# A change to a kernel

A Trainium2 kernel in raw Bass for eight cores. Each change is traced through the code before it is run; then its result is given, and at the end why.

## The inputs

From the reference program:

~~~python
D_MODEL = 1024
BATCH = 8
SEQ = 2048
DEPTH = 1
GRID_W = 64
CTX_LEN = 256
D_CONV = 512
CONV_K = 3
MLA_HEADS = 8
QK_NOPE = 64
QK_ROPE = 32
V_DIM = 64
D_MLA = MLA_HEADS * V_DIM
Q_LORA = 256
KV_LORA = 128
ROPE_THETA = 10000.0
Q_BLOCK = 128
N_BRANCH = 2
LN_EPS = 1e-5
RMS_EPS = 1e-6
DEEPNORM_ALPHA = (2.0 * DEPTH) ** 0.25
DEEPNORM_BETA = (8.0 * DEPTH) ** -0.25
N_IN = 4 * D_CONV + Q_LORA + KV_LORA + QK_ROPE + D_MLA + N_BRANCH * D_MODEL
def setup_inputs(seed: int = 0) -> dict:
    key = jax.random.key(seed)
    ks = jax.random.split(key, 20)
    f32 = jnp.float32
    def nrm(k, shape, s):
        return jax.random.normal(k, shape, f32) * s
    L = DEPTH
    return {
        "x": nrm(ks[0], (BATCH, SEQ, D_MODEL), 1.0),
        "c": nrm(ks[1], (BATCH, D_MODEL), 1.0),
        "ctx": nrm(ks[2], (BATCH, CTX_LEN, D_MODEL), 1.0),
        "c_ctx": nrm(ks[3], (D_MODEL,), 1.0),
        "w_ada": nrm(ks[4], (L, D_MODEL, 3 * D_MODEL), 0.5 * D_MODEL ** -0.5),
        "b_ada": nrm(ks[5], (L, 3 * D_MODEL), 0.01),
        "w_in": nrm(ks[6], (L, D_MODEL, N_IN), D_MODEL ** -0.5),
        "conv_w": nrm(ks[7], (L, CONV_K, D_CONV), CONV_K ** -0.5),
        "q_norm_g": 1.0 + nrm(ks[8], (L, Q_LORA), 0.02),
        "w_uq": nrm(ks[9], (L, Q_LORA, MLA_HEADS * (QK_NOPE + QK_ROPE)), Q_LORA ** -0.5),
        "kv_norm_g": 1.0 + nrm(ks[10], (L, KV_LORA), 0.02),
        "w_ukv": nrm(ks[11], (L, KV_LORA, MLA_HEADS * (QK_NOPE + V_DIM)), KV_LORA ** -0.5),
        "w_out_conv": nrm(ks[12], (L, D_CONV, D_MODEL), DEEPNORM_BETA * D_CONV ** -0.5),
        "w_out_mla": nrm(ks[13], (L, D_MLA, D_MODEL), DEEPNORM_BETA * D_MLA ** -0.5),
        "w_o": nrm(ks[14], (L, D_MODEL, D_MODEL), DEEPNORM_BETA * D_MODEL ** -0.5),
        "ln_g": 1.0 + nrm(ks[15], (L, D_MODEL), 0.02),
        "ln_b": nrm(ks[16], (L, D_MODEL), 0.01),
    }
~~~

## The kernel

This version passes the check below. Parts that the changes do not touch are left out, as marked.

~~~python
import numpy as np
import concourse.bass as bass
import concourse.mybir as mybir
from concourse.bass_utils import run_bass_kernel_spmd
F32 = mybir.dt.float32
BF16 = mybir.dt.bfloat16
AF = mybir.ActivationFunctionType
ALU = mybir.AluOpType
D = 1024
NTOK = 2048
NCTX = 256
NKEY = NTOK + NCTX
LN_EPS = 1e-5
RMS_EPS = 1e-6
# ... lines 15 to 30 stand in the diff
    if _p >= 2:
        UPS.append(("sq", _p - 1, 0))
    if _p < 5:
        UPS.append(("sk", _p, 0))
    UPS += [("v", _p - 1, kt) for kt in range(KCH[_p - 1][2], KCH[_p - 1][2] + KCH[_p - 1][3])]
    if _p in (2, 3):
        UPS += [("q", 1, h) for h in range(4 * _p - 8, 4 * _p - 4)]
UP_AT = {key: r for r, key in enumerate(UPS)}
SUMS = [(w, ci) for w, ci, _ in UPS if w in ("sk", "sq")]
# ... lines 40 to 47 left out
KB = 1024
def build_program():
# ... lines 50 to 69 left out
    sp, act, pool, pe, dve = nc.sync, nc.scalar, nc.gpsimd, nc.tensor, nc.vector
    sem = nc.alloc_semaphore
    def sb(name, at, shape, dt):
        return nc.alloc_sbuf_tensor_at(name, list(shape), dt, offset=SBUF0 + at)
# ... lines 74 to 81 left out
    s_hxd = sem("hx_by_dve")
    s_hxp = sem("hx_by_pool")
    s_wst = [sem("landed_wst%d" % i) for i in range(3)]
    s_wca = sem("w_cast_by_act")
# ... lines 86 to 92 stand in the diff
    s_vmm = sem("values_product")
    s_uqmm = sem("queries_product")
    s_sq = sem("squares_by_act")
    s_ln = sem("logs_by_act")
    s_rs = sem("rstd_by_act")
    s_kte = sem("even_keys_by_act")
    s_kto = sem("odd_keys_by_dve")
    s_vt = sem("values_by_act")
# ... lines 101 to 105 left out
    s_uqe = sem("queries_by_dve")
    s_krl = [sem("landed_krot%d" % i) for i in range(4)]
    s_gmm = sem("gate_product")
    s_gacc = sem("gate_terms_by_dve")
    s_gbc = sem("gate_by_act")
    s_onesf = sem("fp32_ones")
# ... lines 112 to 118 stand in the diff
    s_d1d = sem("d1_by_dve")
    s_gtmm = sem("gates_product")
    s_brmm = sem("branches_product")
    s_sig = sem("gates_by_act")
# ... lines 123 to 134 left out
    P = [nc.alloc_psum_tensor("pb%d" % i, [128, 1024], F32) for i in range(4)]
    def bank(i):
        return P[i // 2][:, (i % 2) * 512:(i % 2 + 1) * 512]
    ident = sb("ident", 0, [128, 128], F32)
    ones_bf = sb("ones_bf", 512, [128, 128], BF16)
    small = sb("small_sb", 768, [128, 64], F32)
    cs = sb("cs", KB, [128, 8, 32], F32)
    mod = sb("mod", 2 * KB, [128, 32], F32)
    consts = sb("consts", 2 * KB + 128, [128, 8], F32)
    gate_bc = sb("gate_bc", 4 * KB, [128, D], F32)
    hxT = sb("hxT", 8 * KB, [128, 8, NTOK], BF16)
    attT = sb("attT", 40 * KB, [128, 4, NTOK], BF16)
    wst = [sb("wst%d" % i, (56 + 4 * i) * KB, [128, D], F32) for i in range(3)]
    wbf = [sb("wbf%d" % i, (68 + 2 * i) * KB, [128, D], BF16) for i in range(5)]
# ... lines 149 to 158 stand in the diff
            return s_gacc, k + 1 if what == "g" else 9
        by_act = [w == "u" or w == "w" and w_by_act(i) for w, i in STREAM[:u + 1] if w not in ("g", "b")]
        return (s_wca, sum(by_act)) if by_act[-1] else (s_wcp, len(by_act) - sum(by_act))
    def w_cast_count(k):
        return stream_free_count(STREAM_AT["w", k])
    def u_cast_count(i):
        return stream_free_count(STREAM_AT["u", i])
# ... lines 166 to 172 stand in the diff
            return wblk_d[k]
        if what == "u":
            return wukv_d if k == 0 else wuq_d[(k - 1) * 128:k * 128, :]
# ... lines 176 to 184 left out
    def stream_dma(u):
        if u >= 3:
            sp.wait_ge(*stream_free_count(u - 3))
        dst = wst[u % 3][0:1, :] if STREAM[u][0] == "b" else wst[u % 3][:]
        sp.dma_start(out=dst, in_=stream_src(u)).then_inc(s_wst[u % 3], 16)
    def w_cast(k):
        e = act if w_by_act(k) else pool
        u = STREAM_AT["w", k]
        e.wait_ge(s_wst[u % 3], 16 * (u // 3 + 1))
        if k >= 5:
            e.wait_ge(*w_used_count(k - 5))
        if w_by_act(k):
            act.copy(out=wbf[k % 5][:], in_=wst[u % 3][:]).then_inc(s_wca, 1)
        else:
            pool.tensor_copy(out=wbf[k % 5][:], in_=wst[u % 3][:]).then_inc(s_wcp, 1)
# ... lines 200 to 212 left out
    cqn = sb("cqn", 185 * KB, [128, 2, NTOK], BF16)
    wuq_bf = sb("wuq_bf", 193 * KB, [128, 2, 1024], BF16)
    tabq = [sb("tabq%d" % i, (197 + 4 * i) * KB, [128, 1024], F32) for i in range(2)]
    modrow = t1
# ... lines 217 to 224 stand in the diff
        return 1 + 2 * n + hf
    def hx_counts(ci, kc):
        if ci == 0:
            return s_hxd, kc + 1
        if ci == 1:
            return (s_hxd, 8 + kc // 2 + 1) if kc % 2 == 0 else (s_hxp, kc // 2 + 1)
        return s_hxp, 4 + 8 * (ci - 2) + kc + 1
    def hx_cols(kc, s):
        at = (kc % 4) * 8 + (kc // 4) * 2 + s
        return mod[:, at:at + 1], mod[:, at + 4:at + 5]
# ... lines 235 to 238 left out
    def up_bank(key):
        return bank(4 + UP_AT[key] % 4)
    def up_mm_count(key):
        what, ci, i = key
        if what in ("sk", "sq"):
# ... lines 244 to 249 left out
    def sync_0():
        sp.dma_start(out=small[:], in_=small_d).then_inc(s_small, 16)
        for kc in range(8):
            sp.dma_start(out=wa[kc][:], in_=wada_d[kc * 128:(kc + 1) * 128, 0:2048]).then_inc(s_wa[kc], 16)
        stream_dma(0)
        stream_dma(1)
        sp.dma_start(out=xst[0][:].rearrange("p k t -> p (k t)"),
                     in_=ctxT_d.rearrange("p k t -> p (k t)")).then_inc(s_xst[0], 16)
# ... lines 258 to 270 left out
        def krot_dma(ci):
            k0, W = KCH[ci][0:2]
# ... lines 273 to 276 left out
            src = krot[ci % 2][64:128, :W].unsqueeze(1).to_broadcast([64, 4, W])
# ... lines 278 to 304 left out
    def gpsimd_0():
        pool.memset(cs[:], 0.0).then_inc(s_pool_const, 1)
# ... lines 307 to 313 left out
        pool.memset(ones_bf[:], 1.0).then_inc(s_pool_const, 1)
# ... lines 315 to 321 left out
        def modulate(n, kc):
            u = x_use(n, kc // 4)
            shift, scale = hx_cols(kc, 0)
            pool.wait_ge(s_xst[u % 3], 16 * (u // 3 + 1))
            pool.tensor_scalar(out=hxT[:, kc, n * 512:(n + 1) * 512], in0=xst[u % 3][:, kc % 4, :], scalar1=scale,
                               scalar2=shift, op0=ALU.mult, op1=ALU.add).then_inc(s_hxp, 1)
        def rotary(ci):
            pool.wait_ge(s_hxp, 8 * ci if ci < 4 else 28)
# ... lines 330 to 333 left out
            pool.tensor_tensor(out=krot[ci % 2][64:128, :], in0=t1[64:128, :], in1=t2[64:128, :],
                               op=ALU.add).then_inc(s_krot, 1)
            pool.wait_ge(s_krot, ci)
# ... lines 337 to 345 stand in the diff
            rotary(n)
            for kc in range(4, 8):
                modulate(n, kc)
        rotary(4)
    def scalar_0():
# ... lines 351 to 353 left out
        act.activation(out=cs[:, :, 0:2], in_=small[:, 0:16].rearrange("p (k s) -> p k s", s=2),
# ... lines 355 to 359 left out
        def scale_up(i):
            u = STREAM_AT["u", i]
            dst, g = (wukv_bf[:], gkv_sb) if i == 0 else (wuq_bf[:, i - 1, :], gq_sb[:, i - 1:i])
            act.wait_ge(s_wst[u % 3], 16 * (u // 3 + 1))
            act.activation(out=dst, in_=wst[u % 3][:], func=AF.Copy, scale=g).then_inc(s_wca, 1)
        scale_up(0)
        def square(ci, what, dst, src):
            act.wait_ge(s_px, px_count(ci, what if what == 0 else what + 1))
            act.activation(out=dst, in_=src, func=AF.Square).then_inc(s_sq, 1)
        def rstd(what, ci, dst, width):
# ... lines 370 to 375 left out
            act.activation(out=dst, in_=up_bank((what, ci, 0))[:, :dst.shape[1]], func=AF.Ln, bias=consts[:, 0:1],
                           scale=1.0 / width).then_inc(s_ln, 1)
            act.wait_ge(s_ln, i + 1)
            act.activation(out=dst, in_=dst, func=AF.Exp, scale=-0.5).then_inc(s_rs, 1)
        def even_keys(ci):
            k0, W = KCH[ci][0:2]
            for c in range(4):
                act.wait_ge(s_ktmm, 4 * ci + c + 1)
                act.copy(out=kT[0:64, 2 * c, k0:k0 + W], in_=up_bank(("k", ci, c))[0:64, :W]).then_inc(s_kte, 1)
# ... lines 385 to 393 stand in the diff
                act.wait_ge(*up_mm_count(("sk", ci - 1, 0)))
            square(ci, 0, sqk[:, :W], bank(0)[:, :W])
        def square_queries(ci, h):
            if ci >= 2:
                act.wait_ge(*up_mm_count(("sq", ci - 1, 0)))
            square(ci, 1 + h, sqq[:, h, :], bank(2 + h))
        square_keys(0)
        rstd("sk", 0, rsk[:, :NCTX], 128.0)
        w_cast(2)
        w_cast(3)
# ... lines 404 to 411 left out
        for ci in range(2, 5):
# ... lines 413 to 422 left out
    def tensor_0():
        pe.wait_ge(s_cs, 1)
        for kc in range(8):
            pe.wait_ge(s_wa[kc], 16)
            for j in range(4):
                ins = pe.matmul(bank(7)[32 * j:32 * j + 32, :], lhsT=cs[:, kc, :], rhs=wa[kc][:, j * 512:(j + 1) * 512],
# ... lines 429 to 432 left out
        for b in range(4):
            ins = pe.transpose(bank(6)[:, b * 128:(b + 1) * 128], modrow[:, b * 128:(b + 1) * 128], ident[:])
        ins.then_inc(s_modtp, 1)
        def compressed(ci, what):
            W = KCH[ci][1]
# ... lines 438 to 447 left out
            for kc in range(8):
# ... lines 449 to 451 left out
                ins = pe.matmul(bank(what)[:, :W], lhsT=wbf[what][:, kc * 128:(kc + 1) * 128], rhs=rhs, start=(kc == 0),
# ... lines 453 to 468 left out
        def sum_keys(ci):
            W = KCH[ci][1]
# ... lines 471 to 481 left out
        def keys(ci):
            W = KCH[ci][1]
# ... lines 484 to 516 left out
        for ci in range(2, 5):
# ... lines 518 to 530 left out
    def vector_0():
# ... lines 532 to 544 left out
        for kc in range(8):
            shift, scale = hx_cols(kc, 1)
# ... lines 547 to 549 left out
        for kc in range(0, 8, 2):
            u = x_use(0, kc // 4)
            shift, scale = hx_cols(kc, 0)
# ... lines 553 to 555 left out
        def norm_keys(ci):
            W = KCH[ci][1]
# ... lines 558 to 565 left out
        def odd_keys(ci):
            k0, W = KCH[ci][0:2]
            for c in range(4):
                dve.wait_ge(s_ktmm, 4 * ci + c + 1)
                dve.tensor_copy(out=kT[64:128, 2 * c + 1, k0:k0 + W],
                                in_=up_bank(("k", ci, c))[64:128, :W]).then_inc(s_kto, 1)
        def rotary_terms(ci):
            n = ci - 1
            dve.wait_ge(s_px, px_count(ci, 1))
# ... lines 575 to 577 left out
            dve.tensor_tensor(out=t1[64:128, :], in0=bank(1)[64:128, :], in1=tabk[64:128, n, :],
                              op=ALU.mult).then_inc(s_t12, 1)
            dve.tensor_tensor(out=t2[64:128, :], in0=bank(1)[0:64, :], in1=tabk[0:64, n, :],
                              op=ALU.mult).then_inc(s_t12, 1)
        def queries(heads):
            dve.wait_ge(s_pool_const, 11)
            dve.wait_ge(s_tq[0], 32)
            for h in heads:
                dve.wait_ge(s_uqmm, h + 1)
                dve.tensor_tensor(out=qT[:, 0, h, :], in0=up_bank(("q", 1, h)), in1=tab_q(0, h),
                                  op=ALU.mult).then_inc(s_uqe, 1)
        dve.wait_ge(s_px, 2)
        dve.tensor_copy(out=krot[0][64:128, 0:NCTX], in_=bank(1)[64:128, 0:NCTX]).then_inc(s_krc, 1)
# ... lines 591 to 594 left out
        for ci in range(2, 5):
# ... lines 596 to 599 left out
            if ci < 4:
                queries(range(4 * ci - 8, 4 * ci - 4))
        odd_keys(4)
# ... lines 603 to 738 stand in the diff
                            start=(kc == 0), stop=(kc == 7))
# ... lines 740 to 752 stand in the diff
    def sync_2():
        for u in range(PRE_D1, len(STREAM)):
# ... lines 755 to 819 stand in the diff
                dve.wait_ge(s_d1d, base + 4 + t)
                dve.scalar_tensor_tensor(out=v[:], in0=u[:, t:NTOK + t], scalar=convw_sb[:, 3 * j + t:3 * j + t + 1],
# ... lines 822 to 839 stand in the diff
    sgl = [sb("sgl%d" % i, (178 + 2 * i) * KB, [128, 512], F32) for i in range(2)]
    rr = [sb("rr%d" % i, (182 + 4 * i) * KB, [128, D], F32) for i in range(4)]
    lnb = sb("lnb", 198 * KB, [128, D], F32)
    st6 = [sb("st6_%d" % i, 202 * KB + 64 * i, [128, 12], F32) for i in range(4)]
    mv = [sb("mv%d" % i, 202 * KB + 256 + 32 * i, [128, 4], F32) for i in range(4)]
    lng, xs2 = gate_bc, wst
    def yd(t, step):
        return 6 * t + step if t < 12 else 72 + 4 * (t - 12) + step
    USES, FIRST = [], {}
    for what, m in UNITS:
        FIRST[what, m] = len(USES)
# ... lines 851 to 853 left out
            USES += [(s_yd, yd(m, 1))] * 2
    def gbank(m, t):
        return dbank(FIRST["G", m] + t)
# ... lines 857 to 863 stand in the diff
        sp.dma_start(out=lng[:], in_=lng_d.partition_broadcast(128)).then_inc(s_lnc[0], 16)
        sp.dma_start(out=lnb[:], in_=lnb_d.partition_broadcast(128)).then_inc(s_lnc[1], 16)
        for t in range(3):
            sp.dma_start(out=xs2[t][:], in_=x_d[t * 128:(t + 1) * 128, :]).then_inc(s_xs2[t], 16)
        for t in range(16):
            if t + 3 < 16:
                sp.wait_ge(s_yd, yd(t, 1))
                sp.dma_start(out=xs2[t % 3][:], in_=x_d[(t + 3) * 128:(t + 4) * 128, :]).then_inc(s_xs2[t % 3], 16)
            if t < 15:
                if t < 14:
                    sp.wait_ge(s_yp, 2 * t + 2 if t < 12 else 24 + t - 11)
                else:
                    sp.wait_ge(s_yz, 4)
                sp.dma_start(out=out_d[t * 128:(t + 1) * 128, :], in_=rr[t % 4][:]).then_inc(s_out[t % 4], 16)
        for hf in range(2):
            sp.wait_ge(s_yz, 6 + 2 * hf)
            sp.dma_start(out=out_d[15 * 128:16 * 128, hf * 512:(hf + 1) * 512],
                         in_=rr[3][:, hf * 512:(hf + 1) * 512]).then_inc(s_out[3], 16)
        for s in range(4):
            sp.wait_ge(s_out[s], 64 if s < 3 else 80)
    def gpsimd_3():
        pool.wait_ge(s_lnc[1], 16)
        for t in range(12):
# ... lines 887 to 890 left out
            pool.tensor_tensor(out=rr[s][:], in0=rr[s][:], in1=lnb[:], op=ALU.add).then_inc(s_yp, 1)
        for t in range(12, 14):
            pool.wait_ge(s_yz, t - 11)
            pool.tensor_tensor(out=rr[t % 4][:], in0=rr[t % 4][:], in1=lnb[:], op=ALU.add).then_inc(s_yp, 1)
    def norm_tile(t):
        act.wait_ge(s_yp, 2 * t + 1)
        act.wait_ge(s_yd, 6 * t + 6)
        act.activation(out=rr[t % 4][:], in_=rr[t % 4][:], func=AF.Identity,
                       scale=mv[t % 4][:, 3:4]).then_inc(s_ya, 1)
    def scalar_3():
        join_2(act)
        act.preload_act_table(AF.Sigmoid)
        for what, m in UNITS:
            if what == "G":
                for t, dst in enumerate((sgc, sgl)):
# ... lines 906 to 908 left out
                    act.activation(out=dst[m % 2][:], in_=gbank(m, t), func=AF.Sigmoid).then_inc(s_sig, 1)
# ... lines 910 to 913 left out
        for t in range(12, 16):
# ... lines 915 to 918 left out
            act.activation(out=mv[s][:, 3:4], in_=mv[s][:, 2:3], func=AF.Exp, scale=-0.5).then_inc(s_yrs, 1)
            act.wait_ge(s_yrs, k + 1)
            act.activation(out=mv[s][:, 2:3], in_=mv[s][:, 0:1], func=AF.Identity, scale=mv[s][:, 3:4]).then_inc(s_yn, 1)
            for cols in ((slice(0, D),) if t < 15 else (slice(0, 512), slice(512, D))):
                act.activation(out=rr[s][:, cols], in_=rr[s][:, cols], func=AF.Identity,
                               scale=mv[s][:, 3:4]).then_inc(s_yn, 1)
    def tensor_3():
        def bank_free(use):
# ... lines 927 to 933 stand in the diff
                bank_free(FIRST["G", m] + t)
                if n == 0:
                    pe.wait_ge(*r_cast_count(8 + 2 * i + t))
                for kc in range(8):
                    ins = pe.matmul(gbank(m, t), lhsT=wgt[:, 2 * i + t, kc * 128:(kc + 1) * 128],
                                    rhs=hxT[:, kc, n * 512:(n + 1) * 512], start=(kc == 0), stop=(kc == 7))
                ins.then_inc(s_gtmm, 1)
        def branches(m):
            n, i = divmod(m, 8)
            for t, wb, src in ((2, woc_bf, ycv), (3, wom_bf, attT)):
                bank_free(FIRST["G", m] + t)
                for j in range(4):
                    ins = pe.matmul(gbank(m, t), lhsT=wb[:, j, i * 128:(i + 1) * 128],
                                    rhs=src[:, j, n * 512:(n + 1) * 512], start=(j == 0), stop=(j == 3))
                ins.then_inc(s_brmm, 1)
# ... lines 949 to 952 left out
        for what, m in UNITS:
# ... lines 954 to 957 left out
            else:
# ... lines 959 to 965 left out
                for hf in range(2):
                    for kc in range(8):
                        ins = pe.matmul(wbank(m, hf), lhsT=merged[n % 2][:, kc, (m % 4) * 128:(m % 4 + 1) * 128],
# ... lines 969 to 975 left out
    def vector_3():
        join_2(dve)
        for what, m in UNITS:
# ... lines 979 to 1015 left out
        for hf in range(2):
            cols = slice(hf * 512, (hf + 1) * 512)
            dve.wait_ge(s_yn, 8 + hf)
            dve.scalar_tensor_tensor(out=rr[3][:, cols], in0=rr[3][:, cols], scalar=mv[3][:, 2:3], in1=lng[:, cols],
                                     op0=ALU.subtract, op1=ALU.mult).then_inc(s_yz, 1)
            dve.wait_ge(s_yz, 5 + 2 * hf)
            dve.tensor_tensor(out=rr[3][:, cols], in0=rr[3][:, cols], in1=lnb[:, cols], op=ALU.add).then_inc(s_yz, 1)
# ... lines 1023 to 1025 left out
def _rope_tables():
# ... lines 1027 to 1033 left out
    cr, sr, cc, sc = np.cos(ar), np.sin(ar), np.cos(ac), np.sin(ac)
# ... lines 1035 to 1039 left out
def kernel(x, c, ctx, c_ctx, w_ada, b_ada, w_in, conv_w, q_norm_g, w_uq, kv_norm_g, w_ukv,
# ... lines 1041 to 1044 left out
    w_in = np.ascontiguousarray(np.asarray(w_in, f)[0]); conv_w = np.asarray(conv_w, f)[0]
    q_norm_g = np.asarray(q_norm_g, f)[0]; w_uq = np.asarray(w_uq, f)[0]
    kv_norm_g = np.asarray(kv_norm_g, f)[0]; w_ukv = np.asarray(w_ukv, f)[0]
    w_out_conv = np.ascontiguousarray(np.asarray(w_out_conv, f)[0])
    w_out_mla = np.ascontiguousarray(np.asarray(w_out_mla, f)[0])
    w_o = np.ascontiguousarray(np.asarray(w_o, f)[0]); ln_g = np.asarray(ln_g, f)[0]; ln_b = np.asarray(ln_b, f)[0]
    B = x.shape[0]
    C, S = _rope_tables()
    CT, ST = C.T.reshape(32, 4, 512).transpose(1, 0, 2), S.T.reshape(32, 4, 512).transpose(1, 0, 2)
    tab_q = np.ascontiguousarray(np.concatenate([CT, ST], 1))
    tab_k = np.ascontiguousarray(np.concatenate([ST, ST, CT, CT], 1))
# ... lines 1056 to 1064 stand in the diff
    wq = w_uq.reshape(256, 8, 96)
    qn, qr, qs = wq[:, :, 0:64], wq[:, :, 64:96], _swap32(wq[:, :, 64:96])
    even, odd = np.concatenate([qn, qr, qs], axis=2), np.concatenate([qr, qs, qn], axis=2)
    w_uq_aug = np.ascontiguousarray(np.stack([even[:, 0::2], odd[:, 1::2]], axis=2).reshape(256, 1024))
    wkv = w_ukv.reshape(128, 8, 128)
    w_ukv_r = np.ascontiguousarray(
        np.concatenate([wkv[:, :, 0:64].reshape(128, 512), wkv[:, :, 64:128].reshape(128, 512)], axis=1))
    bada = b_ada[0:2048].reshape(4, 4, 128).transpose(2, 1, 0)
    bada2 = np.repeat(bada[:, :, :, None], 2, axis=3).reshape(128, 32)
# ... lines 1074 to 1079 stand in the diff
    nc = _CACHE["nc"]
    in_maps = []
    for b in range(B):
        cc = np.stack([c[b].reshape(8, 128).T, cctx_cols], axis=2).reshape(128, 16)
        small = np.ascontiguousarray(np.concatenate([cc, bada2, convw, gq, gkv, np.zeros((128, 1), f)], axis=1))
        x_t = np.ascontiguousarray(x[b].reshape(4, 512, 8, 128).transpose(0, 3, 2, 1))
        ctx_t = np.ascontiguousarray(ctx[b].reshape(NCTX, 8, 128).transpose(2, 1, 0))
# ... lines 1087 to 1093 stand in the diff
    return out
~~~

## The check

Each version is built for the chip and then run in the instruction-level simulator with its race detector on. The run must end, and the outputs must be finite and agree with the reference within bounds. A version can fail by a data race, a semaphore race, a deadlock, NaN or inf, wrong values, a read of memory that it has not written, or a refusal by the build. The simulator fills memory that was never written with NaN and refuses most reads of bytes that still belong to an earlier tile.

## Change 1, to the kernel above

~~~diff
--- before.py
+++ after.py
@@ -15,16 +15,40 @@
 ALPHA = 2.0 ** 0.25
 SM_SCALE = 96.0 ** -0.5
 KCH = [(0, 256, 0, 2)] + [(256 + 512 * n, 512, 2 + 4 * n, 4) for n in range(4)]
-STEPS = [(qc, c, hh, ktp) for qc in range(4) for c in range(4) for hh in range(2) for ktp in range(9)]
+NQUAD, NK = 8, 144
+STEPS = [(k, p) for k in range(NK) for p in range(2)]
 NST = len(STEPS)
-STREAM = [("w", 0), ("w", 1), ("u", 0), ("w", 2), ("w", 3), ("u", 1), ("u", 2)] + [("g", i) for i in range(8)] + [("b", 0)]
-STREAM += [("w", k) for k in range(4, 9)]
+PXU = [(t, j, n) for j in range(2) for t, n in [("xc", 0), ("cc", 0), ("xc", 1), ("cc", 1), ("xc", 2), ("cc", 2),
+                                                ("xc", 3), ("cc", 3), ("bc", 0), ("bc", 1), ("bc", 2), ("bc", 3)]]
+FILLS, FILL_PARTS, FILL_END = [], {}, {}
+_px = iter(PXU)
+for _q in range(NQUAD):
+    _heads = [("q", _q // 2 + 1, 4 * (_q % 2) + i) for i in range(4)] if _q < 6 else []
+    _units = [next(_px) for _ in range(3 if _q < 6 else 4 if _q == 6 else 2)]
+    if _heads:
+        _units = [_heads[0], _units[0], _heads[1], _units[1], _heads[2], _units[2], _heads[3]]
+    _k = 18 * _q + 2
+    for _u in _units:
+        _parts = 2 if _u[0] == "q" else 8
+        for _c in range(0, _parts, 2):
+            FILL_PARTS[_k] = (len(FILLS), _c, _c + 2)
+            _k += 1
+        FILL_END[_k - 1] = len(FILLS)
+        FILLS.append(_u)
+FILL_AT = {unit: r for r, unit in enumerate(FILLS)}
+GATE_AT = {18 * q + k: 4 * q + i for q in range(2) for i, k in enumerate((4, 8, 11, 15))}
+GATE_AT[40] = 8
+CONV_AT = {FILL_K + d: (j, d) for j in range(2) for FILL_K in
+           [k for k, r in FILL_END.items() if FILLS[r] == ("cc", j, 3)] for d in range(3)}
+STREAM = [("w", 0), ("w", 1), ("u", 0), ("w", 2), ("w", 3), ("u", 1), ("u", 2), ("w", 4), ("w", 5)]
+STREAM += [("g", 0), ("g", 1), ("w", 6), ("g", 2), ("g", 3), ("w", 7), ("g", 4), ("g", 5), ("w", 8), ("g", 6), ("g", 7)]
+STREAM += [("b", 0)] + [("w", k) for k in range(9, 15)]
 _res = iter(range(32))
-for _k in range(9, 24):
-    STREAM += [("w", _k), ("r", next(_res))] + ([("r", next(_res))] if _k < 18 else [])
+for _k in range(15, 24):
+    STREAM += [("w", _k), ("r", next(_res)), ("r", next(_res))]
 STREAM += [("r", i) for i in _res]
 STREAM_AT = {item: u for u, item in enumerate(STREAM)}
-PRE_D1 = STREAM_AT["w", 9]
+PRE_D1 = STREAM_AT["w", 15]
 UPS = [("sk", 0, 0)]
 for _p in range(1, 6):
     UPS += [("k", _p - 1, c) for c in range(4)]
@@ -86,7 +110,6 @@
     s_wcp = sem("w_cast_by_pool")
     s_tk = [sem("landed_tab_k%d" % i) for i in range(4)]
     s_tq = [sem("landed_tab_q%d" % i) for i in range(4)]
-    s_vones = sem("v_ones")
     s_px = sem("compressed_product")
     s_ss = sem("sum_of_squares")
     s_ktmm = sem("keys_product")
@@ -112,7 +135,12 @@
     s_qk = sem("scores")
     s_exp = sem("exponentials")
     s_pv = sem("pv_product")
-    s_ad = sem("att_by_dve")
+    s_acc = sem("sums_copied_by_dve")
+    s_rec = sem("reciprocals_by_dve")
+    s_att = sem("att_by_dve")
+    s_fmm = sem("fill_product")
+    s_fe = sem("fill_by_dve")
+    s_cv = sem("early_conv_by_dve")
     s_u0 = sem("u_ends")
     s_d1mm = sem("d1_product")
     s_d1a = sem("d1_by_act")
@@ -149,10 +177,12 @@
     bada_sb, convw_sb = small[:, 16:48], small[:, 48:60]
     gq_sb, gkv_sb = small[:, 60:62], small[:, 62:63]
     kT = sb("kT", 78 * KB, [128, 8, NKEY], BF16)
-    Vaug = sb("Vaug", 114 * KB, [128, 18, 768], BF16)
-    qT = sb("qT", 141 * KB, [128, 4, 8, 512], BF16)
+    vals = sb("vals", 114 * KB, [128, 18, 512], BF16)
+    qT = sb("qT", 132 * KB, [128, 2, 8, 512], BF16)
+    vcv = [sb("vcv%d" % i, (148 + 8 * i) * KB, [128, NTOK], F32) for i in range(2)]
+    u = sb("u", 164 * KB, [128, NTOK + 2], F32)
     def w_by_act(k):
-        return k < 4 or k >= 9
+        return k < 4 or k >= 15
     def stream_free_count(u):
         what, k = STREAM[u]
         if what in ("g", "b"):
@@ -166,7 +196,11 @@
     def r_cast_count(i):
         return stream_free_count(STREAM_AT["r", i])
     def w_used_count(k):
-        return (s_px, 15 + k) if k < 4 else (s_d1mm, 4 * (k - 4) + 4)
+        if k < 4:
+            return s_px, 15 + k
+        if k < 10:
+            return s_fmm, FILL_AT[("xc", "cc", "bc")[(k - 4) % 3], (k - 4) // 3, 3] + 1
+        return s_d1mm, 4 * (k - 10) + 4
     def stream_src(u):
         what, k = STREAM[u]
         if what == "w":
@@ -217,8 +251,10 @@
     def tab_q(n, h):
         return tabq[n % 2][:, 0:512] if h % 2 else tabq[n % 2][:, 512:1024]
     def tabq_dma(n):
-        if n >= 2:
-            sp.wait_ge(s_uqe, 8 * (n - 1))
+        if n == 2:
+            sp.wait_ge(s_uqe, 8)
+        elif n == 3:
+            sp.wait_ge(s_fe, FILL_AT["q", 1, 7] + 1)
         sp.dma_start(out=tabq[n % 2][0:64, 0:512], in_=tabq_d[n]).then_inc(s_tq[n], 16)
         sp.dma_start(out=tabq[n % 2][64:128, 512:1024], in_=tabq_d[n]).then_inc(s_tq[n], 16)
     def x_use(n, hf):
@@ -337,9 +373,6 @@
         pool.wait_ge(s_mod, 3)
         for kc in range(1, 8, 2):
             modulate(0, kc)
-        for g in range(6):
-            pool.memset(Vaug[:, 3 * g:3 * g + 3, :].rearrange("p k (c s d) -> p k c s d", c=4, s=3)[:, :, :, 1, :],
-                        1.0).then_inc(s_vones, 1)
         for n in range(1, 4):
             for kc in range(4):
                 modulate(n, kc)
@@ -385,9 +418,7 @@
         def values(ci):
             for kt in range(KCH[ci][2], KCH[ci][2] + KCH[ci][3]):
                 act.wait_ge(s_vmm, kt + 1)
-                act.wait_ge(s_vones, kt // 3 + 1)
-                act.copy(out=Vaug[:, kt, :].rearrange("p (c s d) -> p c s d", c=4, s=3)[:, :, 0:3:2, :],
-                         in_=up_bank(("v", ci, kt)).rearrange("p (c t d) -> p c t d", c=4, t=2)).then_inc(s_vt, 1)
+                act.copy(out=vals[:, kt, :], in_=up_bank(("v", ci, kt))).then_inc(s_vt, 1)
         def square_keys(ci):
             W = KCH[ci][1]
             if ci:
@@ -603,136 +634,191 @@
         norm_queries(4)
     sync_0(), gpsimd_0(), scalar_0(), tensor_0(), vector_0()
     pt = [sb("pt%d" % i, (173 + 2 * i) * KB, [128, 1024], BF16) for i in range(4)]
-    rden = [sb("rden%d" % i, (181 + 2 * i) * KB, [128, 512], F32) for i in range(2)]
+    den = sb("den", 181 * KB, [128, 512], F32)
+    att_f = [sb("att_f%d" % i, at * KB, [128, 512], F32) for i, at in enumerate((183, 205))]
     ones_f = sb("ones_f", 0, [128, 128], F32)
-    Sps, accp = P[0:3], P[3]
-    def acc(g):
-        return accp[:, (g % 2) * 512:(g % 2 + 1) * 512]
-    def att_rows(g):
-        return (slice(0, 64), slice(64, 128)) if g % 2 == 0 else (slice(64, 128), slice(0, 64))
+    Sps, num, den_ps, fill_ps = P[0:2], (bank(4), bank(5)), bank(6), bank(7)
+    def fill_used(unit):
+        return s_fe, FILL_AT[unit] + 1
     def sync_1():
         tabq_dma(2)
-        for u in range(10, PRE_D1):
-            stream_dma(u)
+        for at in range(10, STREAM_AT["w", 9]):
+            stream_dma(at)
         tabq_dma(3)
+        for at in range(STREAM_AT["w", 9], PRE_D1):
+            stream_dma(at)
     def gpsimd_1():
         pool.wait_ge(s_modtp, 1)
         pool.memset(ones_f[:], 1.0).then_inc(s_onesf, 1)
-        for k in range(4, 9):
+        pool.wait_ge(s_hxd, 12)
+        pool.wait_ge(s_hxp, 28)
+        pool.memset(u[:, 0:1], 0.0).then_inc(s_u0, 1)
+        pool.memset(u[:, NTOK + 1:NTOK + 2], 0.0).then_inc(s_u0, 1)
+        for k in range(4, 15):
             w_cast(k)
     def scalar_1():
-        for i in range(NST):
+        for i, (k, p) in enumerate(STEPS):
             act.wait_ge(s_qk, i + 1)
-            if i >= 4:
-                act.wait_ge(s_pv, i - 3)
-            act.activation(out=pt[i % 4][:], in_=Sps[i % 3][:], func=AF.Exp, scale=SM_SCALE).then_inc(s_exp, 1)
+            if k >= 2:
+                act.wait_ge(s_pv, 3 * (k - 1))
+            act.activation(out=pt[i % 4][:], in_=Sps[i % 2][:], func=AF.Exp, scale=SM_SCALE).then_inc(s_exp, 1)
         for hf in range(2):
             act.wait_ge(s_gmm, 1)
             act.copy(out=gate_bc[:, hf * 512:(hf + 1) * 512], in_=bank(hf)).then_inc(s_gbc, 1)
     def tensor_1():
         def scores(i):
-            qc, c, hh, ktp = STEPS[i]
-            h = 2 * c + hh
+            k, p = STEPS[i]
+            quad, kt = divmod(k, 18)
+            qc, h0 = quad // 2, 4 * (quad % 2) + 2 * p
             if i == 0:
                 pe.wait_ge(s_ckvn, 5)
                 pe.wait_ge(s_t12, 8)
                 for r, n in ((0, 48), (1, 32), (2, 48), (3, 32)):
                     pe.wait_ge(s_krl[r], n)
+                pe.wait_ge(s_kte, 20)
+                pe.wait_ge(s_kto, 20)
             elif i == 1:
                 pe.wait_ge(s_cqn, 8)
-            elif i == 2:
-                pe.wait_ge(s_ln, 9)
-                pe.wait_ge(s_kte, 20)
-                pe.wait_ge(s_kto, 20)
-                pe.wait_ge(s_vt, 18)
             else:
-                pe.wait_ge(s_exp, i - 2)
-            if ktp == 0:
-                if qc == 0:
-                    pe.wait_ge(s_kto if hh else s_kte, 16 + c + 1)
-                pe.wait_ge(s_uqe, 8 * qc + h + 1)
+                pe.wait_ge(s_exp, i - 1)
             for j in range(2):
-                kt = 2 * ktp + j
-                ins = pe.matmul(Sps[i % 3][:, j * 512:(j + 1) * 512], lhsT=kT[:, h, kt * 128:(kt + 1) * 128],
-                                rhs=qT[:, qc, h, :], start=True, stop=True)
+                if kt == 0:
+                    pe.wait_ge(*((s_uqe, h0 + j + 1) if qc == 0 else fill_used(("q", qc, h0 + j))))
+                ins = pe.matmul(Sps[i % 2][:, j * 512:(j + 1) * 512], lhsT=kT[:, h0 + j, kt * 128:(kt + 1) * 128],
+                                rhs=qT[:, qc % 2, h0 + j, :], start=True, stop=True)
             ins.then_inc(s_qk, 1)
+        def sums(k):
+            quad, kt = divmod(k, 18)
+            pe.wait_ge(s_exp, 2 * k + 2)
+            for part in range(3):
+                if kt == 0 and quad:
+                    pe.wait_ge(s_acc, 3 * (quad - 1) + part + 1)
+                for h in range(4):
+                    at = (4 * (quad % 2) + h) * 64 + 32 * (part - 1)
+                    lhsT = ones_bf[:, 0:32] if part == 0 else vals[:, kt, at:at + 32]
+                    out = den_ps if part == 0 else num[part - 1]
+                    ins = pe.matmul(out[32 * h:32 * h + 32, :], lhsT=lhsT,
+                                    rhs=pt[(2 * k + h // 2) % 4][:, (h % 2) * 512:(h % 2 + 1) * 512], start=(kt == 0),
+                                    stop=(kt == 17))
+                ins.then_inc(s_pv, 1)
+        def fill(k):
+            r, c0, c1 = FILL_PARTS[k]
+            what, a, b = FILLS[r]
+            if c0 == 0:
+                if r:
+                    pe.wait_ge(s_fe, r)
+                if what != "q":
+                    pe.wait_ge(*w_cast_count(4 + 3 * a + ("xc", "cc", "bc").index(what)))
+            for c in range(c0, c1):
+                if what == "q":
+                    ins = pe.matmul(fill_ps, lhsT=wuq_bf[:, c, b * 128:(b + 1) * 128], rhs=cqn[:, c, a * 512:(a + 1) * 512],
+                                    start=(c == 0), stop=(c == 1))
+                else:
+                    w = wbf[(4 + 3 * a + ("xc", "cc", "bc").index(what)) % 5]
+                    ins = pe.matmul(fill_ps, lhsT=w[:, c * 128:(c + 1) * 128], rhs=hxT[:, c, b * 512:(b + 1) * 512],
+                                    start=(c == 0), stop=(c == 7))
+            if k in FILL_END:
+                ins.then_inc(s_fmm, 1)
         scores(0)
         scores(1)
-        for i, (qc, c, hh, ktp) in enumerate(STEPS):
-            g = 8 * qc + 2 * c + hh
-            if i + 2 < NST:
-                scores(i + 2)
-            elif i + 2 == NST:
-                pe.wait_ge(s_exp, NST - 2)
+        pe.wait_ge(s_uqe, 8)
+        pe.wait_ge(s_ln, 9)
+        pe.wait_ge(s_vt, 18)
+        for k in range(NK):
+            if k + 1 < NK:
+                scores(2 * k + 2)
+                if k in FILL_PARTS:
+                    fill(k)
+                scores(2 * k + 3)
+            else:
+                pe.wait_ge(s_exp, NST - 1)
                 pe.wait_ge(s_gacc, 9)
                 pe.wait_ge(s_onesf, 1)
                 for hf in range(2):
                     ins = pe.matmul(bank(hf), lhsT=ones_f[:], rhs=gate_bc[:, hf * 512:(hf + 1) * 512], start=True,
                                     stop=True)
                 ins.then_inc(s_gmm, 1)
-            if ktp == 0 and g >= 2:
-                pe.wait_ge(s_ad, 2 * (g - 1))
-            if ktp == 0 and 1 <= g <= 24:
-                pe.wait_ge(s_uqe, 8 + g)
-            pe.wait_ge(s_exp, i + 1)
-            vbase = c * 192 + hh * 64
-            for j in range(2):
-                kt = 2 * ktp + j
-                ins = pe.matmul(acc(g), lhsT=Vaug[:, kt, vbase:vbase + 128], rhs=pt[i % 4][:, j * 512:(j + 1) * 512],
-                                start=(kt == 0), stop=(kt == 17))
-            ins.then_inc(s_pv, 1)
-            if ktp == 5 and g < 24:
-                if g:
-                    pe.wait_ge(s_ad, 2 * g)
-                h = g % 8
-                for k in range(2):
-                    ins = pe.matmul(acc(g + 1), lhsT=wuq_bf[:, k, h * 128:(h + 1) * 128],
-                                    rhs=cqn[:, k, (qc + 1) * 512:(qc + 2) * 512], start=(k == 0), stop=(k == 1))
-                ins.then_inc(s_uqmm, 1)
+            sums(k)
     def vector_1():
-        for g in range(32):
-            qc, h = divmod(g, 8)
-            if qc < 3:
-                if h == 0:
-                    dve.wait_ge(s_tq[qc + 1], 32)
-                dve.wait_ge(s_uqmm, 8 + g + 1)
-                dve.tensor_tensor(out=qT[:, qc + 1, h, :], in0=acc(g + 1), in1=tab_q(qc + 1, h),
-                                  op=ALU.mult).then_inc(s_uqe, 1)
-            nrow, drow = att_rows(g)
-            dve.wait_ge(s_pv, 9 * g + 9)
-            dve.reciprocal(out=rden[g % 2][nrow, :], in_=acc(g)[drow, :]).then_inc(s_ad, 1)
-            dve.wait_ge(s_ad, 2 * g + 1)
-            dve.tensor_tensor(out=attT[nrow, h // 2, qc * 512:(qc + 1) * 512], in0=acc(g)[nrow, :],
-                              in1=rden[g % 2][nrow, :], op=ALU.mult).then_inc(s_ad, 1)
+        def fill_out(r):
+            what, a, b = FILLS[r]
+            dve.wait_ge(s_fmm, r + 1)
+            if what == "q":
+                if b == 0:
+                    dve.wait_ge(s_tq[a], 32)
+                dve.tensor_tensor(out=qT[:, a % 2, b, :], in0=fill_ps, in1=tab_q(a, b), op=ALU.mult).then_inc(s_fe, 1)
+            elif what == "xc":
+                dve.tensor_copy(out=u[:, 1 + b * 512:1 + (b + 1) * 512], in_=fill_ps).then_inc(s_fe, 1)
+            elif what == "cc":
+                dve.wait_ge(*fill_used(("xc", a, b)))
+                dve.tensor_tensor(out=u[:, 1 + b * 512:1 + (b + 1) * 512], in0=fill_ps,
+                                  in1=u[:, 1 + b * 512:1 + (b + 1) * 512], op=ALU.mult).then_inc(s_fe, 1)
+            else:
+                dve.wait_ge(s_cv, 3 * a + 3)
+                dve.tensor_tensor(out=vcv[a][:, b * 512:(b + 1) * 512], in0=fill_ps, in1=vcv[a][:, b * 512:(b + 1) * 512],
+                                  op=ALU.mult).then_inc(s_fe, 1)
+        def gate_term(g):
+            at = STREAM_AT["g", g] if g < 8 else STREAM_AT["b", 0]
+            dve.wait_ge(s_wst[at % 3], 16 * (at // 3 + 1))
+            if g == 0:
+                dve.tensor_scalar_mul(out=gate_bc[:], in0=wst[at % 3][:], scalar1=cs[:, 0, 0:1]).then_inc(s_gacc, 1)
+                return
+            dve.wait_ge(s_gacc, g)
             if g < 8:
-                u = STREAM_AT["g", g]
-                dve.wait_ge(s_wst[u % 3], 16 * (u // 3 + 1))
-                if g == 0:
-                    dve.tensor_scalar_mul(out=gate_bc[:], in0=wst[u % 3][:], scalar1=cs[:, 0, 0:1]).then_inc(s_gacc, 1)
-                else:
-                    dve.wait_ge(s_gacc, g)
-                    dve.scalar_tensor_tensor(out=gate_bc[:], in0=wst[u % 3][:], scalar=cs[:, g, 0:1], in1=gate_bc[:],
-                                             op0=ALU.mult, op1=ALU.add).then_inc(s_gacc, 1)
-            if g == 8:
-                u = STREAM_AT["b", 0]
-                dve.wait_ge(s_gacc, 8)
-                dve.wait_ge(s_wst[u % 3], 16 * (u // 3 + 1))
-                dve.tensor_tensor(out=gate_bc[0:1, :], in0=gate_bc[0:1, :], in1=wst[u % 3][0:1, :],
+                dve.scalar_tensor_tensor(out=gate_bc[:], in0=wst[at % 3][:], scalar=cs[:, g, 0:1], in1=gate_bc[:],
+                                         op0=ALU.mult, op1=ALU.add).then_inc(s_gacc, 1)
+            else:
+                dve.tensor_tensor(out=gate_bc[0:1, :], in0=gate_bc[0:1, :], in1=wst[at % 3][0:1, :],
                                   op=ALU.add).then_inc(s_gacc, 1)
+        def conv(j, t):
+            if t == 0:
+                dve.wait_ge(s_u0, 2)
+                dve.wait_ge(*fill_used(("cc", j, 3)))
+                dve.tensor_scalar_mul(out=vcv[j][:], in0=u[:, 0:NTOK], scalar1=convw_sb[:, 3 * j:3 * j + 1]).then_inc(s_cv, 1)
+            else:
+                dve.wait_ge(s_cv, 3 * j + t)
+                dve.scalar_tensor_tensor(out=vcv[j][:], in0=u[:, t:NTOK + t], scalar=convw_sb[:, 3 * j + t:3 * j + t + 1],
+                                         in1=vcv[j][:], op0=ALU.mult, op1=ALU.add).then_inc(s_cv, 1)
+        def sums_out(quad):
+            for part, dst, src in ((0, den, den_ps), (1, att_f[0], num[0]), (2, att_f[1], num[1])):
+                dve.wait_ge(s_pv, 3 * (18 * quad + 17) + part + 1)
+                dve.tensor_copy(out=dst[:], in_=src).then_inc(s_acc, 1)
+        def attend(quad, step):
+            if step < 2:
+                cols = slice(256 * step, 256 * step + 256)
+                dve.wait_ge(s_acc, 3 * quad + 1)
+                dve.reciprocal(out=den[:, cols], in_=den[:, cols]).then_inc(s_rec, 1)
+            else:
+                dve.wait_ge(s_rec, 2 * quad + 2)
+                dve.wait_ge(s_acc, 3 * quad + 3)
+                dve.tensor_tensor(out=attT[:, 2 * (quad % 2) + step - 2, (quad // 2) * 512:(quad // 2 + 1) * 512],
+                                  in0=att_f[step - 2][:], in1=den[:], op=ALU.mult).then_inc(s_att, 1)
+        for k in range(NK):
+            quad, kt = divmod(k, 18)
+            if quad and kt < 4:
+                attend(quad - 1, kt)
+            if k in FILL_END:
+                fill_out(FILL_END[k])
+            if k in GATE_AT:
+                gate_term(GATE_AT[k])
+            if k in CONV_AT:
+                conv(*CONV_AT[k])
+            if kt == 17:
+                sums_out(quad)
+        for step in range(4):
+            attend(NQUAD - 1, step)
     def join_1(e):
-        e.wait_ge(s_ad, 64)
+        e.wait_ge(s_att, 16)
     sync_1(), gpsimd_1(), scalar_1(), tensor_1(), vector_1()
     ycv = sb("ycv", 78 * KB, [128, 4, NTOK], BF16)
     woc_bf = sb("woc_bf", 94 * KB, [128, 4, D], BF16)
     wom_bf = sb("wom_bf", 102 * KB, [128, 4, D], BF16)
     wgt = sb("wgt", 110 * KB, [128, 16, D], BF16)
     wo_bf = sb("wo_bf", 142 * KB, [128, 8, D], BF16)
-    sgm = [sb("sgm%d" % i, (158 + 2 * i) * KB, [128, 512], F32) for i in range(2)]
-    xcs = sb("xcs", 162 * KB, [128, NTOK], F32)
-    v = sb("v", 170 * KB, [128, NTOK], F32)
-    u = sb("u", 178 * KB, [128, NTOK + 2], F32)
+    v = sb("v", 181 * KB, [128, NTOK], F32)
+    sgm = [sb("sgm%d" % i, (189 + 2 * i) * KB, [128, 512], F32) for i in range(2)]
     def dbank(r):
-        return bank((r + 2) % 8)
+        return bank((2, 3, 6, 7, 4, 5, 0, 1)[r % 8])
     def px(k, n, out):
         for kc in range(8):
             ins = pe.matmul(out, lhsT=wbf[k % 5][:, kc * 128:(kc + 1) * 128], rhs=hxT[:, kc, n * 512:(n + 1) * 512],
@@ -740,13 +826,13 @@
         return ins
     def d1_out_count(r):
         w, n = divmod(r, 4)
-        if w < 4:
+        if w < 6:
             return s_d1a, r + 1
-        j, t = divmod(w - 4, 4)
-        return [(s_d1a, 16 + 8 * j + n + 1), (s_d1d, 16 + 15 * j + n + 1), (s_d1d, 16 + 15 * j + 7 + n + 1),
-                (s_d1a, 16 + 8 * j + 4 + n + 1)][t]
+        j, t = divmod(w - 6, 4)
+        return [(s_d1a, 24 + 8 * j + n + 1), (s_d1d, 24 + 15 * j + n + 1), (s_d1d, 24 + 15 * j + 7 + n + 1),
+                (s_d1a, 24 + 8 * j + 4 + n + 1)][t]
     def silu_used(si):
-        return si + 1 if si < 16 else 16 + 15 * ((si - 16) // 4) + 11 + (si - 16) % 4 + 1
+        return si + 1 if si < 24 else 24 + 15 * ((si - 24) // 4) + 11 + (si - 24) % 4 + 1
     def resident(i):
         return woc_bf[:, i, :] if i < 4 else wom_bf[:, i - 4, :] if i < 8 else wgt[:, i - 8, :] if i < 24 else \
             wo_bf[:, i - 24, :]
@@ -755,65 +841,75 @@
             stream_dma(u)
     def gpsimd_2():
         join_1(pool)
-        pool.memset(u[:, 0:1], 0.0).then_inc(s_u0, 1)
-        pool.memset(u[:, NTOK + 1:NTOK + 2], 0.0).then_inc(s_u0, 1)
         for i in range(32):
             at = STREAM_AT["r", i]
             pool.wait_ge(s_wst[at % 3], 16 * (at // 3 + 1))
             if i == 24:
                 pool.wait_ge(s_gbc, 2)
+                pool.wait_ge(s_d1d, 24)
             if i < 24:
                 pool.tensor_copy(out=resident(i), in_=wst[at % 3][:]).then_inc(s_wcp, 1)
             else:
                 pool.tensor_tensor(out=resident(i), in0=wst[at % 3][:], in1=gate_bc[:], op=ALU.mult).then_inc(s_wcp, 1)
     def scalar_2():
         act.preload_act_table(AF.Silu)
-        for w in range(20):
-            if 1 <= w < 16:
-                w_cast(8 + w)
+        for w in range(14):
+            if 1 <= w < 10:
+                w_cast(14 + w)
             for n in range(4):
-                if w < 4 or w % 4 == 3:
-                    si = 4 * w + n if w < 4 else 16 + 4 * ((w - 4) // 4) + n
+                if w < 6 or w in (9, 13):
+                    si = 4 * w + n if w < 6 else 24 + 4 * ((w - 6) // 4) + n
                     act.wait_ge(s_d1mm, 4 * w + n + 1)
+                    if si == 0:
+                        join_1(act)
                     if si >= 2:
                         act.wait_ge(s_d1d, silu_used(si - 2))
                     act.activation(out=sgm[si % 2][:], in_=dbank(4 * w + n), func=AF.Silu).then_inc(s_d1a, 1)
-                elif w % 4 == 0:
-                    j = (w - 4) // 4
+                elif w in (6, 10):
                     act.wait_ge(s_d1mm, 4 * w + n + 1)
-                    if j:
-                        act.wait_ge(s_d1d, 16 + 15 * (j - 1) + n + 1)
-                    act.copy(out=xcs[:, n * 512:(n + 1) * 512], in_=dbank(4 * w + n)).then_inc(s_d1a, 1)
+                    if n == 0:
+                        act.wait_ge(*((s_cv, 6) if w == 6 else (s_d1d, 31)))
+                    act.copy(out=u[:, 1 + n * 512:1 + (n + 1) * 512], in_=dbank(4 * w + n)).then_inc(s_d1a, 1)
     def tensor_2():
-        for r in range(80):
+        for r in range(56):
             w, n = divmod(r, 4)
-            if r < 4:
-                pe.wait_ge(s_exp, NST - 1 + r // 2)
-            elif r == 4:
-                pe.wait_ge(s_ad, 64)
+            if r < 2:
+                pe.wait_ge(s_exp, NST)
+            elif r == 2:
+                pe.wait_ge(s_acc, 22)
+            elif r == 3:
+                pe.wait_ge(s_fe, len(FILLS))
+            elif r in (4, 5):
+                pe.wait_ge(s_acc, 19 + r)
             elif r in (6, 7):
                 pe.wait_ge(s_gbc, r - 5)
             if n == 0:
-                pe.wait_ge(*w_cast_count(4 + w))
+                pe.wait_ge(*w_cast_count(10 + w))
             if r >= 8:
                 pe.wait_ge(*d1_out_count(r - 8))
-            px(4 + w, n, dbank(r)).then_inc(s_d1mm, 1)
+            px(10 + w, n, dbank(r)).then_inc(s_d1mm, 1)
     def vector_2():
-        join_1(dve)
         for c in range(4):
             for n in range(4):
                 dve.wait_ge(s_d1a, 4 * c + n + 1)
+                if c + n == 0:
+                    join_1(dve)
                 dve.tensor_tensor(out=attT[:, c, n * 512:(n + 1) * 512], in0=attT[:, c, n * 512:(n + 1) * 512],
                                   in1=sgm[n % 2][:], op=ALU.mult).then_inc(s_d1d, 1)
-        dve.wait_ge(s_u0, 2)
-        for j in range(4):
-            base = 16 + 15 * j
+        dve.wait_ge(s_fe, len(FILLS))
+        for j in range(2):
             for n in range(4):
-                r = 4 * (4 + 4 * j + 1) + n
+                dve.wait_ge(s_d1a, 16 + 4 * j + n + 1)
+                dve.tensor_tensor(out=ycv[:, j, n * 512:(n + 1) * 512], in0=sgm[n % 2][:],
+                                  in1=vcv[j][:, n * 512:(n + 1) * 512], op=ALU.mult).then_inc(s_d1d, 1)
+        for j in range(2, 4):
+            base = 24 + 15 * (j - 2)
+            for n in range(4):
+                r = 4 * (6 + 4 * (j - 2) + 1) + n
                 dve.wait_ge(s_d1mm, r + 1)
-                dve.wait_ge(s_d1a, 16 + 8 * j + n + 1)
+                dve.wait_ge(s_d1a, 24 + 8 * (j - 2) + n + 1)
                 dve.tensor_tensor(out=u[:, 1 + n * 512:1 + (n + 1) * 512], in0=dbank(r),
-                                  in1=xcs[:, n * 512:(n + 1) * 512], op=ALU.mult).then_inc(s_d1d, 1)
+                                  in1=u[:, 1 + n * 512:1 + (n + 1) * 512], op=ALU.mult).then_inc(s_d1d, 1)
             dve.wait_ge(s_d1d, base + 4)
             dve.tensor_scalar_mul(out=v[:], in0=u[:, 0:NTOK], scalar1=convw_sb[:, 3 * j:3 * j + 1]).then_inc(s_d1d, 1)
             for t in (1, 2):
@@ -822,18 +918,18 @@
                                          in1=v[:], op0=ALU.mult, op1=ALU.add).then_inc(s_d1d, 1)
             dve.wait_ge(s_d1d, base + 7)
             for n in range(4):
-                r = 4 * (4 + 4 * j + 2) + n
+                r = 4 * (6 + 4 * (j - 2) + 2) + n
                 dve.wait_ge(s_d1mm, r + 1)
                 dve.tensor_tensor(out=v[:, n * 512:(n + 1) * 512], in0=dbank(r), in1=v[:, n * 512:(n + 1) * 512],
                                   op=ALU.mult).then_inc(s_d1d, 1)
             for n in range(4):
-                dve.wait_ge(s_d1a, 16 + 8 * j + 4 + n + 1)
+                dve.wait_ge(s_d1a, 24 + 8 * (j - 2) + 4 + n + 1)
                 dve.wait_ge(s_d1d, base + 7 + n + 1)
                 dve.tensor_tensor(out=ycv[:, j, n * 512:(n + 1) * 512], in0=sgm[n % 2][:],
                                   in1=v[:, n * 512:(n + 1) * 512], op=ALU.mult).then_inc(s_d1d, 1)
     def join_2(e):
-        e.wait_ge(s_d1a, 48)
-        e.wait_ge(s_d1d, 76)
+        e.wait_ge(s_d1a, 40)
+        e.wait_ge(s_d1d, 54)
     sync_2(), gpsimd_2(), scalar_2(), tensor_2(), vector_2()
     merged = [sb("merged%d" % i, (158 + 8 * i) * KB, [128, 8, 512], BF16) for i in range(2)]
     sgc = [sb("sgc%d" % i, (174 + 2 * i) * KB, [128, 512], F32) for i in range(2)]
@@ -857,7 +953,7 @@
     def wbank(t, hf):
         return dbank(FIRST["W", t] + hf)
     def wtile(t):
-        return P[(FIRST["W", t] + 2) % 8 // 2]
+        return P[(1, 3, 2, 0)[FIRST["W", t] % 8 // 2]]
     def sync_3():
         sp.wait_ge(*stream_free_count(len(STREAM) - 1))
         join_2(sp)
@@ -927,7 +1023,7 @@
             if use >= 8:
                 pe.wait_ge(*USES[use - 8])
             else:
-                pe.wait_ge(*d1_out_count(72 + use))
+                pe.wait_ge(*d1_out_count(48 + use))
         def gates(m):
             n, i = divmod(m, 8)
             for t in range(2):
@@ -1056,9 +1152,16 @@
     kr = w_in[:, 2432:2464]
     krs = _swap32(kr)
     cols = [w_in[:, 2304:2432], np.concatenate([krs, krs, kr, kr], axis=1), w_in[:, 2048:2176], w_in[:, 2176:2304]]
-    cols += [w_in[:, 2464 + i * 128:2464 + (i + 1) * 128] for i in range(4)]
-    for j in range(4):
-        cols += [w_in[:, o + j * 128:o + (j + 1) * 128] for o in (0, 1024, 512, 1536)]
+    ch = np.arange(512)
+    order = (4 * (ch // 256) + ch % 128 // 32) * 64 + ch // 128 % 2 * 32 + ch % 32
+    part = {"xc": 0, "bc": 512, "cc": 1024, "gc": 1536}
+    def conv_cols(what, j):
+        return w_in[:, part[what] + j * 128:part[what] + (j + 1) * 128]
+    cols += [conv_cols(what, j) for j in range(2) for what in ("xc", "cc", "bc")]
+    gm = w_in[:, 2464:2976][:, order]
+    cols += [gm[:, i * 128:(i + 1) * 128] for i in range(4)]
+    cols += [conv_cols("gc", 0), conv_cols("gc", 1)]
+    cols += [conv_cols(what, j) for j in range(2, 4) for what in ("xc", "cc", "bc", "gc")]
     for i in range(8):
         cols += [w_in[:, o + i * 128:o + (i + 1) * 128] for o in (2976, 4000)]
     w_blk = np.ascontiguousarray(np.stack([w.reshape(8, 128, 128).transpose(1, 0, 2).reshape(128, D) for w in cols], 0))
@@ -1074,6 +1177,7 @@
     bada_gate = np.ascontiguousarray(b_ada[2048:3072].reshape(1, D))
     convw = np.ascontiguousarray(conv_w.reshape(3, 4, 128).transpose(2, 1, 0).reshape(128, 12))
     gq, gkv = q_norm_g.reshape(2, 128).T, kv_norm_g.reshape(1, 128).T
+    w_om = np.ascontiguousarray(w_out_mla[order])
     cctx_cols = c_ctx.reshape(8, 128).T
     if "nc" not in _CACHE:
         _CACHE["nc"] = build_program()
@@ -1087,7 +1191,7 @@
         in_maps.append({
             "x": np.ascontiguousarray(x[b]), "x_t": x_t, "ctx_t": ctx_t, "small": small, "w_ada": w_ada,
             "bada_gate": bada_gate, "w_blk": w_blk, "w_uq": w_uq_aug, "w_ukv": w_ukv_r, "w_oc": w_out_conv,
-            "w_om": w_out_mla, "w_o": w_o, "ln_g": ln_g, "ln_b": ln_b, "tab_q": tab_q, "tab_k": tab_k,
+            "w_om": w_om, "w_o": w_o, "ln_g": ln_g, "ln_b": ln_b, "tab_q": tab_q, "tab_k": tab_k,
         })
     res = run_bass_kernel_spmd(nc, in_maps, core_ids=list(range(B)))
     out = np.stack([np.asarray(r["out"], f) for r in res.results], axis=0)
~~~

### Trace

1. Hunks, in order.
- Top: `STEPS` becomes (k, p) over 144×2. `PXU`, `FILLS`, `FILL_PARTS`, `FILL_END`, `GATE_AT`, `CONV_AT` are new, and `STREAM` is reordered.
- Semaphores: `s_vones` and `s_ad` go; `s_acc`, `s_rec`, `s_att`, `s_fmm`, `s_fe`, `s_cv` come.
- Layout: `vals`, two-slot `qT`, `vcv`, `u`, `w_by_act`, `w_used_count`, `tabq_dma`.
- Phase 0: the ones memsets go, and values are copied plainly.
- Phase 1: rewritten, with banks 0-3 for scores, 4-5 numerators, 6 denominators and 7 fills.
- Phase 2: 56 units instead of 80, new bank order, new counts; `xcs` goes.
- Phase 3: `wtile` and `bank_free`. Host: column order, `w_om`.

2. Fill tables. Quads 0 to 5 have four heads (one part each) and three conv units (four parts each): 16 slots, k=18q+2..18q+17. Quad 6 has 4×4=16 slots; quad 7 has two units, k=128..135. Conv units number 18+4+2=24, the length of `PXU`. The last fill lies below k=143, where `fill` is not called. The tables close.

3. Layout. `vals` is 18·512·2=18 KiB, 114..132; `qT` 16 KiB, 132..148; `vcv` 148..164; `u` 164 KiB plus 8200 bytes, before `pt` at 173. `att_f[1]` is 205..207, where `tabq` ends at 205. The Trainium skill gives about 208 KiB usable; `SBUF0` and lines 200-212 are left out, so the base and the phase 0 buffers under `vcv` and `u` are unseen. The pool memsets of `u` wait `s_hxd` 12 and `s_hxp` 28, which are all the modulations (8+4 and 4+24). DVE fills come after `s_fmm`, and PE had waited `s_ckvn` 5, `s_t12` 8, `s_krl`, `s_cqn` 8 first. No printed line conflicts.

4. Handover of PSUM. Are the upper banks free at the first `sums(0)`? Their readers include logs, even and odd keys, values and queries. PE waits `s_kte`/`s_kto` 20 at step 0, then `s_uqe` 8, `s_ln` 9, `s_vt` 18. Banks 0-1 are covered by `s_ckvn` 5 and `s_t12` 8, banks 2-3 by `s_cqn` 8. Closed.

5. Score loop. `scores(i)` waits `s_exp >= i-1`, so exp i-2 has left `Sps[i%2]`. Exp at k waits `s_pv >= 3*(k-1)`, which is `sums(k-2)`, the last reader of that `pt` slot. At k=0: scores 2 needs exp 0, scores 3 needs exp 1, sums waits 2. Middle k=70: scores 142 waits 141, scores 143 waits 142, sums waits 142; exp 142 (k=71) waits `s_pv` 210=sums(69), already issued. Last k=143: the gate product in banks 0-1 waits `s_exp` 287, meaning exp 286, which read P[0]. No cycle.

6. Are the `sums` groups legal? Each output is 32 partitions at 32h, in its own quadrant; the skill's PSUM page makes zero regions bank × quadrant, so four `start` matmuls in one bank do not clear each other. The pt index (2k+h//2)%4 with column half h%2 matches `h0 = 4*(quad%2)+2*p`, j. Evacuation waits 3·(18q+17)+part+1; the next quad waits `s_acc` 3(q-1)+part+1 for the same bank. Quad 1 part 0: `s_acc` 1, the denominator copy. Closed.

7. Two-slot `qT`. Quad 2 fills chunk 2 heads 0-3 into slot 0, read last in quad 0; quad 3 fills heads 4-7, read last in quad 1. DVE waits `s_fmm`, and the TensorE page states matmuls complete in program order. Scores for quad 2 wait `s_fe` for chunk 1 heads 0-3, filled in quad 0. `tabq[1]` is reloaded after head 7 of chunk 1. Closed.

8. Could the stream deadlock? Indices: w4=7, w5=8, g0=9, w6=11, w8=17, b=20, w9=21, w14=26, w15=27. The first ten keep the same three-back sources as the seven unchanged items. w9's cast waits xc0 n=3 (quad 2), w12's xc1 n=3 (quad 6), w14's bc1 n=3 (quad 7); w9 is needed only in quad 6, w10-14 in phase 2. g items depend on `s_gacc` and early pool casts. DMA 24 waits w9's cast. Pool order w4..w14, then r, agrees with `stream_free_count`. No cycle.

9. Conv. cc(0,3) ends at k=47; conv at 47, 48, 49; bc(0,0) ends at 52 and waits `s_cv` 3. For j=1: 117, 118, 119, then bc at 121 waits 6. xc(1,0) overwrites `u` in quad 4, after that `s_cv` 3 wait. The in-place cc reads `u` after `fill_used(("xc", a, b))`. Closed.

10. `den` is rewritten at kt=17; attend of the earlier quad reads it at kt 2-3. Is that write-after-read ordered? Both are on the FIFO Vector queue, and later fills pass through `s_fe` and back via `s_fmm` before it. In quad 7 fills end at 131 and 135, and PE's fill at 132 waits `s_fe`. Reciprocals at both halves are waited by `s_rec` 2q+2. Ordered.

11. Phase 2. Bank order 2, 3, 6, 7, 4, 5, 0, 1: waits `s_exp` 288, 288, `s_acc` 22, all `s_fe`, `s_acc` 23, 24, `s_gbc` 1, 2 match last readers. `silu_used`: 16 attT products plus 8 early ycv=24, then 15 per block; 24+30=54 and 24+16=40 equal `join_2`. Act's copy into `u` waits `s_cv` 6, then `s_d1d` 31, the end of block 2's conv. `wo_bf` 142..158 lies over `vcv`; pool waits `s_d1d` 24. `v` and `sgm` lie over `cqn`, read last by PE before `s_d1mm`; `att_f` and `den` are covered by `join_1`. w_cast(23) waits `s_d1mm` 36; units 32-35 need `s_d1a` 25..28 and w18's cast, all already issued. Closed.

12. Phase 3 uses units 48..55 as predecessors, right for 56. `wtile` (1,3,2,0) agrees with the bank order for even `FIRST`, which the old pairing also needed.

13. Host order: block 2·(quad%2)+half, partition 32h+d maps to head 4·(ch//256)+ch%128//32, dim 32·(ch//128%2)+ch%32. The gate columns and `w_om` rows both use `order`. Blocks 4-9 are xc, cc, bc for j=0, 1; 10-13 gates; 14-15 gc; 16-23 the rest, 24 in all as before. Values agree.

14. Weighing: no fault found in printed lines. The riskiest new access is the fill of `u` and `vcv` over phase 0 memory, covered by the `s_hxd` 12 and `s_hxp` 28 waits and PE's entry waits; the residue is the unseen layout at lines 200-212. A pass is forecast.

Verdict before the run: it passes the check (chance of passing: 79 in 100).

### Result

The version passed the check. It also gave the right result on a Trainium2 chip.

## Why change 1 passed

A near version deadlocked:

~~~text
DeadlockException: Deadlock detected!
simulate(): machine quiescent with 5 timeline(s) still parked — deadlock:
  Core 0: PL is stuck at I-1042 (EventSemaphore, just before kernel.py:655): hx_by_dve (Sem117) is 12 and must be >= 16. Everything found on this core that adds to it has run; DVE I-885 (TensorScalarPtr, kernel.py:585) is the last in program order.
  Core 0: PE is stuck at I-2025 (EventSemaphore, just before kernel.py:718): w_cast_by_pool (Sem123) is 0 and must be >= 1. PL I-1047 (TensorCopy, kernel.py:233) would add 1, but comes 5 instructions after I-1042, where PL is stuck; 42 more instructions would add to it.
[cut]
~~~

From that version to this one:

~~~diff
--- before.py
+++ after.py
@@ -651,5 +651,5 @@
         pool.wait_ge(s_modtp, 1)
         pool.memset(ones_f[:], 1.0).then_inc(s_onesf, 1)
-        pool.wait_ge(s_hxd, 16)
+        pool.wait_ge(s_hxd, 12)
         pool.wait_ge(s_hxp, 28)
         pool.memset(u[:, 0:1], 0.0).then_inc(s_u0, 1)
~~~

The change makes phase 1's early convolution depend on Pool. Before fill unit `("xc", 0, 0)`, PE waits `w_cast_count(4)`, which is count 1 of `s_wcp`. Pool reaches `w_cast(4)` only after its two waits ahead of the `u` memsets, so both targets must be reachable.

The code fixes the totals. DVE adds 8 to `s_hxd` for the context and one for each even `kc` of the first token chunk: 12. `hx_counts` agrees, since its largest DVE value is `8 + 6 // 2 + 1`. Pool adds 4 + 24 = 28 to `s_hxp`. `pool.wait_ge(s_hxd, 12)` therefore asks for every DVE modulation and no more.

The near version differs only there, asking for 16. Its message shows "hx_by_dve (Sem117) is 12 and must be >= 16", with everything that adds to it already run. PE is stuck on `w_cast_by_pool` at 0, needing 1, behind Pool. The rule, from code and message: a wait above the total of all increments never ends. One Pool increment plus 42 more is 43, which recounts as 11 weight casts and 32 resident casts.

The waits likely protect phase 0 input under `u`; that layout is left out. Dropping them: not run.

The trace in hindsight. Step 3 decided it: it counted the waits as "all the modulations (8+4 and 4+24)", exactly the totals 12 and 28. Step 8 recounts too: w4 at 7, w9 at 21, w15 at 27, and DMA 24 waiting on item 21. Step 11's 54 and 40 match `join_2`.



Step 3 rested on left-out lines for the buffers beneath `vcv` and `u`, and step 4 on left-out increments behind `s_ckvn` and `s_cqn`. The passing run settles those doubts for the simulator, and the correct chip result shows no harm in that run. Step 8 closed the deadlock question without linking Pool's wait in step 3 to PE's first convolution fill.

To carry over. When a change puts a new wait on an old semaphore ahead of casts that another engine needs, add up every increment of that semaphore and check that the target does not exceed the total.
